# A change to a kernel

A Trainium2 kernel in raw Bass. Each change is traced through the code before it is run; then its result is given, and at the end why.

## The inputs

From the reference program:

~~~python
D_MODEL = 1024
BATCH = 1
SEQ = 256
DEPTH = 2
DEC_BATCH = 8
DEC_SEQ = 4
PAST_LEN = 2048
PAGE_SIZE = 128
CHUNK = 128
A_GROUPS = 8
A_GROUP_DIM = 128
D_A = A_GROUPS * A_GROUP_DIM
D_B = D_MODEL
CONV_W = 31
N_MEM = 256
M_HEADS = 4
M_HEAD_DIM = 256
D_M = M_HEADS * M_HEAD_DIM
PEER_HEADS = 8
PEER_KEY_DIM = 128
PEER_HALF = PEER_KEY_DIM // 2
N_KEYS = 128
N_EXPERTS = N_KEYS * N_KEYS
PEER_TOPK = 16
PEER_BLOCK = 256
EPS = 1e-6
SPLITS = [D_A, 2 * D_A, 2 * D_A + D_B, 2 * D_A + 2 * D_B, 2 * D_A + 2 * D_B + D_M,
          2 * D_A + 2 * D_B + D_M + D_MODEL, 2 * D_A + 2 * D_B + D_M + 2 * D_MODEL]
D_IN = 2 * D_A + 2 * D_B + D_M + 3 * D_MODEL
kernel_name = 'hybrid_sgu_conformer_peer_decoder_step'
_drawn_inputs = setup_inputs
def setup_inputs(seed: int = 0) -> dict:
    key = jax.random.key(seed)
    ks = iter(jax.random.split(key, 40))
    f32 = jnp.float32
    def nrm(shape, scale):
        return jax.random.normal(next(ks), shape, f32) * scale
    def gain(shape):
        return 1.0 + 0.05 * jax.random.normal(next(ks), shape, f32)
    return {
        'x_prompt': nrm((BATCH, SEQ, D_MODEL), 1.0),
        'x_sample': nrm((DEC_BATCH, DEC_SEQ, D_MODEL), 1.0),
        'mem_prompt': nrm((BATCH, N_MEM, D_MODEL), 1.0),
        'cache_mem_k': nrm((DEPTH, DEC_BATCH, N_MEM, M_HEADS, M_HEAD_DIM), 1.0),
        'cache_mem_v': nrm((DEPTH, DEC_BATCH, N_MEM, M_HEADS, M_HEAD_DIM), 1.0),
        'state_conv': nrm((DEPTH, DEC_BATCH, CONV_W - 1, D_B), 0.5),
        'norm_mix_g': gain((DEPTH, D_MODEL)),
        'w_in': nrm((DEPTH, D_MODEL, D_IN), D_MODEL ** -0.5),
        'a_ln_g': gain((DEPTH, D_A)),
        'a_ln_b': nrm((DEPTH, D_A), 0.02),
        'a_ws': nrm((DEPTH, A_GROUPS, CHUNK, CHUNK), 0.5 * CHUNK ** -0.5),
        'a_bs': gain((DEPTH, A_GROUPS, CHUNK)),
        'b_conv_w': nrm((DEPTH, CONV_W, D_B), CONV_W ** -0.5),
        'b_conv_b': nrm((DEPTH, D_B), 0.02),
        'b_ln_g': gain((DEPTH, D_B)),
        'b_ln_b': nrm((DEPTH, D_B), 0.02),
        'mem_norm_g': gain((DEPTH, D_MODEL)),
        'w_mem_k': nrm((DEPTH, D_MODEL, D_M), D_MODEL ** -0.5),
        'w_mem_v': nrm((DEPTH, D_MODEL, D_M), D_MODEL ** -0.5),
        'w_o_a': nrm((DEPTH, D_A, D_MODEL), D_A ** -0.5),
        'w_o_b': nrm((DEPTH, D_B, D_MODEL), D_B ** -0.5),
        'w_o_m': nrm((DEPTH, D_M, D_MODEL), D_M ** -0.5),
        'w_out': nrm((DEPTH, D_MODEL, D_MODEL), 0.5 * D_MODEL ** -0.5),
        'norm_ffn_g': gain((DEPTH, D_MODEL)),
        'peer_wq': nrm((DEPTH, D_MODEL, PEER_HEADS * PEER_KEY_DIM), D_MODEL ** -0.5),
        'peer_keys': nrm((DEPTH, PEER_HEADS, 2, N_KEYS, PEER_HALF), PEER_HALF ** -0.5),
        'peer_u': nrm((DEPTH, N_EXPERTS, D_MODEL), D_MODEL ** -0.5),
        'peer_v': nrm((DEPTH, N_EXPERTS, D_MODEL), (PEER_HEADS * PEER_TOPK) ** -0.5),
        'final_norm_g': gain((D_MODEL,)),
    }
def setup_inputs(seed=0):
    import zlib
    import numpy as np
    out = dict(_drawn_inputs(seed))
    spreads = {}
    factors = {'a_ln_b': 2.787,
     'a_bs': 4.172,
     'b_conv_b': 4.812,
     'b_ln_g': 3.731,
     'b_ln_b': 8.0,
     'norm_ffn_g': 3.812}
    for name, (base, spread) in spreads.items():
        noise = np.random.default_rng([zlib.crc32(name.encode()), seed]).standard_normal(out[name].shape)
        drawn = base * np.exp(spread * noise) if base else spread * noise
        out[name] = __import__('jax').numpy.asarray(drawn.astype(out[name].dtype))
    for name, factor in factors.items():
        out[name] = (out[name] * factor).astype(out[name].dtype)
    return out
~~~

## The kernel

This version passes the check below. Parts that the changes do not touch are left out, as marked.

~~~python
from contextlib import ExitStack
import numpy as np
import concourse.bass as bass
from concourse import mybir
F32 = mybir.dt.float32
U32 = mybir.dt.uint32
ALU = mybir.AluOpType
ACT = mybir.ActivationFunctionType
AX = mybir.AxisListType
P = 128
DEPTH = 2
D = 1024
KB = D // P
T_S = 32
NSEQ, DSEQ = 8, 4
# ... lines 16 to 21 left out
PH, NK, TOPK = 8, 128, 16
# ... lines 23 to 25 left out
COLS = (P, P + T_S)
TB = ((0,), (1, 2))
GROUPS = (4, 5)
STEPS = (8, 10)
# ... lines 30 to 33 left out
SCORE_SLOTS = 10
# ... lines 35 to 39 left out
def items(m):
    if m % 2 == 0:
        kinds = [("glu", 0, 8), ("mk", 0, 1), ("q", 0, 1), ("mk", 1, 2), ("q", 1, 2), ("mk", 2, 3), ("q", 2, 3), ("mk", 3, 4),
# ... lines 43 to 49 stand in the diff
RING = 4
WKIND = [("glu", 8), ("mk", 4), ("mv", 4), ("q", 4), ("va", 4), ("ua", 4), ("mg", 24), ("out", 4), ("wq", 4)]
# ... lines 52 to 56 left out
PER = dict(
    sq=(1, 2), ms=(1, 2), rt=(1, 2), xrow=(1, 2), pe_xt=(2, 3), xnt=(2, 3), head=(1, 1),
    pe_glu=(16, 16), tanh=(8, 8), sig=(8, 8), glu=(8, 8),
    memsq=(1, 0), pe_memsq=(1, 0), memvar=(1, 0), rt_mem=(1, 0), memn=(8, 0), pe_mk=(4, 0), kt=(4, 0), pe_mv=(4, 0), vm=(4, 0),
# ... lines 61 to 81 stand in the diff
    h, across = (3.6, 4.4)[p], (3.5, 4.8)[p]
    kv = 6.9
    def some(name, cost, *numbers):
        return [(f"{name}{i}", cost) for i in numbers]
# ... lines 86 to 92 left out
    if p == 0:
# ... lines 94 to 96 left out
        out += some("va", across, 2, 3) + some("mg", h, 0, 1)
    else:
        out += some("q", h, 0) + S(0) + some("q", h, 1) + S(1) + some("q", h, 2, 3) + T(0) + S(2) + some("va", across, 0)
        out += O(0) + T(1) + S(3) + some("va", across, 1) + O(1) + T(2) + some("va", across, 2) + O(2) + T(3)
# ... lines 101 to 110 stand in the diff
    _at, _place = 0.0, {}
    for _name, _cost in parts(_p):
# ... lines 113 to 122 left out
def emptied(m, name):
    last = TURN[m % 2][name][1]
    kind, i = last.rstrip("0123456789"), int(last[len(last.rstrip("0123456789")):])
    of, k = {"glu": ("glu", i + 1), "mk": ("kt", i + 1), "mv": ("vm", i + 1), "q": ("q", i + 1), "va": ("va", i + 1),
             "ua": ("ua", i + 1), "sg": ("ya", i + 1), "mg": ("mg", i + 1), "out": ("xo", i + 1), "O": ("o", i + 1)}[kind]
# ... lines 128 to 131 left out
def stepper(work):
    head = [next(work, None)]
    def upto(limit):
# ... lines 135 to 141 stand in the diff
            return ctx.enter_context(nc.sbuf_tensor(name, shape, dt))
        def sem(name):
            return ctx.enter_context(nc.semaphore(name))
        S = {name: sem("s_" + name) for name in tuple(PER) + RUN}
# ... lines 146 to 152 stand in the diff
        conv_stored, vn_stored, y_stored = sem("conv_stored"), sem("vn_stored"), sem("y_stored")
        sq_y, ms_y, rt_y = sem("sq_y"), sem("ms_y"), sem("rt_y")
        uv_region = sb("uv", [P, 2 * SLOTS * 2 * D])
# ... lines 156 to 159 left out
        consts = sb("consts", [P, 2 * P + 32 + 16])
        ident, ones = consts[:, 0:P], consts[:, P:2 * P]
        fold = consts[:, 2 * P:2 * P + 32]
        iota16 = consts[:, 2 * P + 32:2 * P + 48]
# ... lines 164 to 170 stand in the diff
        merged_flat = merged[:, :, :].rearrange("p c t -> p (c t)")
        prob = [merged_flat[:, M * i:M * (i + 1)] for i in range(2)]
# ... lines 173 to 184 left out
        sg = sb("sg", [P, 2, COLS[1]])
        rb = sb("rb", [P, COLS[1]])
        taps_s = merged_flat[:, 0:T_S * CONV_W].rearrange("p (n t w) -> p n t w", n=NSEQ, t=DSEQ)
        phase = sb("phase", [P, 4 * D])
        xr = [phase[:, 0:D], phase[0:T_S, D:2 * D]]
# ... lines 190 to 196 stand in the diff
        pqT = phase[:, 0:KB * COLS[1]].rearrange("p (c t) -> p c t", c=KB)
        xnf_s = phase[0:T_S, KB * COLS[1]:KB * COLS[1] + D]
        fing = phase[:, 0:D]
        xnf_p = sb("xnf", [P, D])
        xnf = [xnf_p[:, :], xnf_s]
        xrep = [sb(f"xrep{i}", [P, D]) for i in range(2)]
        scores = sb("scores", [P, SCORE_SLOTS, 256])
# ... lines 204 to 216 left out
        ssq, msq, rt, rstd = (stat[:, 3 * i:3 * i + 3] for i in range(4))
        rsum, rmax, nmax, rinv = (stat[:, 12 + 2 * i:14 + 2 * i] for i in range(4))
        mv = stat[:, 20:26].rearrange("p (t c) -> p t c", t=3)
        bnst = stat[:, 26:38]
        lnv, lrt, lrs = (stat[:, 38 + 2 * i:40 + 2 * i] for i in range(3))
        idx_u = sb("idx_u", [P, 112], U32)
        ids = idx_u[:, 0:32]
        top_i = idx_u[:, 32:64]
        cand_i = idx_u[:, 64:80]
# ... lines 226 to 231 stand in the diff
            n = ITEM[m, kind, i]
            return w_landed[n % RING], 16 * (n // RING + 1)
# ... lines 234 to 237 left out
        def buf(m, kind, i):
            return ring[ITEM[m, kind, i] % RING]
        @block.sync
        def _(sp):
            def load(m, kind, i):
                n = ITEM[m, kind, i]
                l = m // 2
                if n >= RING:
# ... lines 246 to 255 stand in the diff
                else:
                    r = NW * l + WROW[kind, i]
                    sp.dma_start(to, w_in[P * r:P * (r + 1), :]).then_inc(w_landed[n % RING], 16)
            sp.dma_start(x[:, 0], x_in[:, 0]).then_inc(x_landed[0], 16)
            sp.dma_start(consts[:, :], consts_in).then_inc(consts_landed, 16)
            for m in range(PORTIONS):
                l, p = m // 2, m % 2
                rows_l = slice(P * l, P * (l + 1))
                if p == 0:
# ... lines 265 to 272 stand in the diff
                            sp.wait_ge(S["pe_so"], at("pe_so", m, 0))
                        sp.dma_start(ext_s_flat[:, 0:KB * M], mem_in).then_inc(mem_landed, 16)
                        if m == 0:
                            sp.dma_start(x[:, 1], x_in[:, 1]).then_inc(x_landed[1], 16)
                            sp.dma_start(x[0:T_S, 2], x_in[0:T_S, 2]).then_inc(x_landed[2], 16)
                    if p == 1 and n == 0:
                        sp.wait_ge(S["pe_mv"], at("pe_mv", m, 0))
                        sp.dma_start(ext_s_flat, state_in[rows_l, :]).then_inc(state_landed, 16)
                    if p == 1 and n == 4:
# ... lines 282 to 284 left out
                        sp.dma_start(phase[:, 0:2 * D], memk_out[rows_l, :]).then_inc(k_landed, 16)
                        sp.dma_start(phase[:, 2 * D:4 * D], memv_out[rows_l, :]).then_inc(v_landed, 16)
                    load(*it)
                    kind, i = it[1:]
                    if p == 1 and (kind, i) == ("q", 3):
# ... lines 290 to 292 left out
                        sp.dma_start(convs_out[rows_l, :], ext_s_flat).then_inc(conv_stored, 16)
                    if p == 0 and (kind, i) == ("mv", 2):
                        sp.wait_ge(S["kt"], at("kt", m, 4))
                        sp.dma_start(memk_out[rows_l, :], phase[:, 0:2 * D]).then_inc(k_stored, 16)
                    if p == 0 and (kind, i) == ("va", 3):
                        sp.wait_ge(S["vm"], at("vm", m, 4))
                        sp.dma_start(memv_out[rows_l, :], phase[:, 2 * D:4 * D]).then_inc(v_stored, 16)
# ... lines 300 to 312 stand in the diff
            sp.dma_start(y_out[:, 0:D], y_rows_buf[0]).then_inc(y_stored, 16)
            sp.wait_ge(y_rows, 2)
            sp.dma_start(y_out[0:T_S, 2 * D:3 * D], y_rows_buf[2]).then_inc(y_stored, 16)
# ... lines 316 to 320 left out
            sp.wait_ge(vn_stored, DEPTH * 16)
            sp.wait_ge(y_stored, 16 * TILES)
        @block.gpsimd
        def _(pool):
# ... lines 325 to 335 left out
            def mixing(m):
# ... lines 337 to 348 left out
                if p:
# ... lines 350 to 352 left out
                    nc.gpsimd.memset(ext_s_flat[:, 0:256 * NSEQ], 0.0).then_inc(S["seq_zero"], 1)
# ... lines 354 to 369 stand in the diff
                if p:
                    nc.gpsimd.affine_select(out=wsS, in_=wsS, compare_op=ALU.is_ge, fill=0.0, base=0,
                                            pattern=[[0, KB], [1, T_S]], channel_multiplier=-1).then_inc(S["ws_masked"], 1)
# ... lines 373 to 384 left out
        def _(act):
            def A(out, in_, func, name, bias=0.0, scale=1.0, accum=None):
                ins = nc.scalar.activation(out, in_, func, bias=bias, scale=scale, **({} if accum is None else {"accum_out": accum}))
                return ins.then_inc(S[name], 1)
            def mixing(m):
# ... lines 390 to 423 left out
                def mv(i):
# ... lines 425 to 431 left out
                def weigh(h):
                    act.wait_ge(S["nm"], at("nm", m, h + 1))
                    if h >= 2:
                        act.wait_ge(S["pe_pt"], at("pe_pt", m, h - 1))
                    A(prob[h % 2], s_bank[h % 2][:, 0:M], ACT.Exp, "pexp", bias=nmax[:, h % 2:h % 2 + 1], scale=HD ** -0.5,
                      accum=rsum[:, h % 2:h % 2 + 1])
# ... lines 438 to 447 left out
                def va(i):
                    act.wait_ge(S["pe_va"], at("pe_va", m, i + 1))
# ... lines 450 to 459 left out
                    ins.then_inc(S["va"], 1)
# ... lines 461 to 505 left out
                else:
# ... lines 507 to 510 left out
                    weigh(1)
                    yield from q(3)
# ... lines 513 to 521 stand in the diff
                    yield from turned(2)
                    weigh(3)
# ... lines 524 to 535 left out
                act.wait_ge(S["lnv"], at("lnv", m, 1))
# ... lines 537 to 539 left out
                if p:
                    yield place["sv7"]
                    act.wait_ge(S["pe_so"], at("pe_so", m, NSEQ))
# ... lines 543 to 547 left out
                def gates(first, last):
                    for c in range(first, last):
                        yield place[f"mg{c + 1 if c % 8 == 0 else c}"]
                        act.wait_ge(S["pe_proj"], at("pe_proj", m, c + 1))
                        if c >= 2:
                            act.wait_ge(S["mg"], at("mg", m, c - 1))
                        A(sg[:, c % 2, 0:nt], dense(m, f"mg{c}")[:, 0:nt], ACT.Tanh, "gsig", scale=0.5)
                yield from gates(0, 8)
                for i in range(4):
                    yield place[f"ua{i}"]
                    act.wait_ge(S["pe_ua"], at("pe_ua", m, i + 1))
# ... lines 559 to 562 left out
                if p:
                    act.wait_ge(vn_stored, 16 * (l + 1))
# ... lines 565 to 579 left out
                for i, t in enumerate(tiles):
                    r = ROWS[i]
                    act.wait_ge(S["ms_f"], at("ms_f", m, i + 1))
                    A(rt[0:r, t:t + 1], msq[0:r, t:t + 1], ACT.Sqrt, "rt_f")
                yield place["tr2"]
                for i in range(2):
                    act.wait_ge(S["pe_xt2"], at("pe_xt2", m, i + 1))
                    A(xnT[:, 4 * i:4 * i + 4, 0:P], turn[i][:, :].rearrange("p (k t) -> p k t", k=4), ACT.Copy, "xnt2")
                if p:
                    act.wait_ge(S["pe_xt2"], at("pe_xt2", m, 3))
                    A(xnT[:, :, P:P + T_S], turn[2][:, 0:256].rearrange("p (k t) -> p k t", k=8), ACT.Copy, "xnt2")
                def score(k):
                    yield place[f"sc{k}"]
                    n = FIRST[m] + k
# ... lines 594 to 600 stand in the diff
                    A(pqT[:, 2 * i:2 * i + 2, 0:nt], two(turn[i % 3], nt), ACT.Copy, "pq")
                    if i == 1:
                        yield from score(0)
                for k in range(1, STEPS[p]):
                    yield from score(k)
            def repeat_rows(gg, i):
                m, t, _, r0 = GROUP[gg]
                if i == 0:
                    act.wait_ge(S["xfrow"], at("xfrow", m + 1, 0))
# ... lines 610 to 635 left out
            act.wait_ge(consts_landed, 16)
# ... lines 637 to 661 left out
        def _(dve):
            V = nc.vector
            def mixing(m):
# ... lines 665 to 709 left out
                for c in range(KB):
# ... lines 711 to 731 left out
                    if p == 0 and c == 4:
# ... lines 733 to 735 left out
                        for k in range(KB):
                            V.scalar_tensor_tensor(out=memT[:, k], in0=memT[:, k], scalar=g_mem[:, k:k + 1], in1=rb_mem,
                                                   op0=ALU.mult, op1=ALU.mult).then_inc(S["memn"], 1)
                def att_max(h):
                    j = h % 2
                    yield place[f"S{h}"]
                    dve.wait_ge(S["pe_s"], at("pe_s", m, h + 1))
                    V.tensor_reduce(rmax[:, j:j + 1], s_bank[j][:, 0:M], AX.X, ALU.max)
                    dve.drain()
                    V.tensor_scalar(nmax[:, j:j + 1], rmax[:, j:j + 1], -HD ** -0.5, None, ALU.mult).then_inc(S["nm"], 1)
                def att_norm(h):
# ... lines 747 to 749 left out
                    dve.drain()
                    V.tensor_scalar(prob[j], prob[j], rinv[:, j:j + 1], None, ALU.mult).then_inc(S["p"], 1)
# ... lines 752 to 754 left out
                def max_sample(j):
                    dve.wait_ge(S["pe_sk"], at("pe_sk", m, 4 * j + 4))
                    V.tensor_reduce(rmax[:, j:j + 1], s_bank[j][:, 0:M], AX.X, ALU.max)
                    dve.drain()
                    V.tensor_scalar(nmax[:, j:j + 1], rmax[:, j:j + 1], -HD ** -0.5, None, ALU.mult).then_inc(S["nm_s"], 1)
                def norm_sample(j):
                    dve.wait_ge(S["pexp_s"], at("pexp_s", m, j + 1))
                    V.reciprocal(rinv[:, j:j + 1], rsum[:, j:j + 1])
                    dve.drain()
                    V.tensor_scalar(prob[j], prob[j], rinv[:, j:j + 1], None, ALU.mult).then_inc(S["p_s"], 1)
# ... lines 765 to 789 left out
                else:
                    dve.drain()
                    ys = yB[:, :, P:nt]
                    V.tensor_tensor(ys, ys, conv_b.unsqueeze(2).to_broadcast([P, KB, T_S]), ALU.add).then_inc(S["conv_s"], 1)
# ... lines 794 to 799 left out
                    yield from beside("q3", 2)
                    att_norm(1)
# ... lines 802 to 809 stand in the diff
                    att_norm(3)
                    for n in range(5):
# ... lines 812 to 820 left out
                for t in range(1 + p):
                    r = ROWS[t]
                    dve.wait_ge(S["va"], at("va", m, 4))
                    for i in range(2):
                        V.bn_stats(bnst[0:r, 6 * i:6 * i + 6], vn[t][:, 512 * i:512 * (i + 1)])
                    dve.drain()
                    V.bn_aggr(mv[0:r, t], bnst[0:r, :])
                    dve.drain()
# ... lines 829 to 831 left out
                ins.then_inc(S["lnv"], 1)
                if p:
                    yield from beside("sv0", 1)
# ... lines 835 to 846 stand in the diff
                    for c in range(first, last):
                        yield place[f"mg{c + 1 if c % 8 == 0 else c}"]
                        dve.wait_ge(S["pe_proj"], at("pe_proj", m, c + 1))
                        dve.wait_ge(S["gsig"], at("gsig", m, c + 1))
                        gate_c, out = sg[:, c % 2, 0:nt], merged[:, c % KB, 0:nt]
                        own = dense(m, f"mg{c}")[:, 256:256 + nt]
                        if c < KB:
                            V.scalar_tensor_tensor(out=out, in0=gate_c, scalar=1.0, in1=own, op0=ALU.add, op1=ALU.mult).then_inc(S["mg"], 1)
                        else:
                            V.scalar_tensor_tensor(out=gate_c, in0=gate_c, scalar=1.0, in1=own, op0=ALU.add, op1=ALU.mult)
# ... lines 857 to 863 stand in the diff
                    if i == 1:
                        yield from beside("ua3", 2)
                    yield place[f"sg{i}"]
                    conv(2)
                    dve.wait_ge(S["pe_sgu"], at("pe_sgu", m, i + 1))
                    dve.wait_ge(S["ua"], at("ua", m, i + 1))
                    u = yMA[:, 2 * i:2 * i + 2, 0:nt]
                    V.tensor_tensor(u, u, two(dense(m, f"sg{i}"), nt), ALU.mult).then_inc(S["ya"], 1)
# ... lines 872 to 875 left out
                V.scalar_tensor_tensor(out=yB[:, :, 0:nt], in0=s_bank[0][:, 0:nt].unsqueeze(1).to_broadcast([P, KB, nt]), scalar=-1.0 / D,
                                       in1=yB[:, :, 0:nt], op0=ALU.mult, op1=ALU.add).then_inc(S["cd"], 1)
# ... lines 878 to 880 left out
                V.tensor_scalar(rb[:, 0:nt], t_bank[:, 0:nt], 1.0 / D, EPS, ALU.mult, ALU.add).then_inc(S["cvar"], 1)
                dve.wait_ge(S["rt_c"], at("rt_c", m, 1))
                V.reciprocal(rb[:, 0:nt], rb[:, 0:nt])
                dve.drain()
                V.tensor_tensor(yB[:, :, 0:nt], yB[:, :, 0:nt], rb[:, 0:nt].unsqueeze(1).to_broadcast([P, KB, nt]), ALU.mult).then_inc(S["cn"], 1)
                yield from gated(13, 24, 0)
                for i in range(4):
                    yield place[f"out{i}"]
                    dve.wait_ge(S["pe_out"], at("pe_out", m, i + 1))
                    xs, got = x[:, p, 256 * i:256 * (i + 1)], dense(m, f"out{i}")
                    ins = V.scalar_tensor_tensor(out=xs, in0=got[:, 0:256], scalar=0.5, in1=xs, op0=ALU.mult, op1=ALU.add)
                    if p:
                        for g in range(4):
                            xs = x[0:T_S, 2, 256 * i + 64 * g:256 * i + 64 * (g + 1)]
                            ins = V.scalar_tensor_tensor(out=xs, in0=got[32 * g:32 * (g + 1), 256:320], scalar=0.5, in1=xs,
                                                         op0=ALU.mult, op1=ALU.add)
                    ins.then_inc(S["xo"], 1)
                for i, t in enumerate(tiles):
# ... lines 899 to 912 stand in the diff
                dve.drain()
                V.max_index(idx[:, 0:8], vals[:, 0:8], src)
                V.match_replace(scratch, vals[:, 0:8], src, NEG)
                dve.drain()
                V.max(vals[:, 8:16], scratch)
                dve.drain()
                V.max_index(idx[:, 8:16], vals[:, 8:16], scratch)
            def pick_half(s, half):
                if half == 0:
                    m = next(i for i in range(PORTIONS) if s < FIRST[i + 1])
                    dve.wait_ge(S["score"], at("score", m, s - FIRST[m] + 1))
                    dve.drain()
                top16(top_v[:, 16 * half:16 * half + 16], top_i[:, 16 * half:16 * half + 16],
                      scores[:, s % SCORE_SLOTS, NK * half:NK * (half + 1)], rest[:, NK * half:NK * (half + 1)])
            def pick_pairs():
                dve.drain()
# ... lines 929 to 931 left out
                dve.drain()
                top16(cand_v, cand_i, cand, rest)
                dve.drain()
                V.tensor_scalar(ncmax, cand_v[:, 0:1], -1.0, None, ALU.mult).then_inc(S["cmax"], 1)
            def pick_experts(s, l):
                V.tensor_scalar(ab_u[:, 0:16], cand_i, 4, None, ALU.logical_shift_right)
                V.tensor_scalar(ab_u[:, 16:32], cand_i, 15, None, ALU.bitwise_and)
                dve.drain()
                V.tensor_copy(ab_f, ab_u)
                dve.drain()
# ... lines 942 to 944 left out
                dve.drain()
                for half in range(2):
                    part = oh3[:, 16 * half:16 * half + 16]
                    V.tensor_tensor(part, part, top_if[:, 16 * half:16 * half + 16].unsqueeze(1).to_broadcast([P, 16, 16]), ALU.mult)
                dve.drain()
                V.tensor_reduce(pick_k, oh3, AX.X, ALU.add)
                dve.drain()
                V.scalar_tensor_tensor(out=eid_f, in0=pick_k[:, 0:16], scalar=float(NK), in1=pick_k[:, 16:32], op0=ALU.mult, op1=ALU.add)
                dve.drain()
                V.tensor_scalar(ids[:, 16 * (s % 2):16 * (s % 2) + 16], eid_f, float(NEXP * l), None, ALU.add).then_inc(S["ids"], 1)
            def gates(s):
                dve.wait_ge(S["gexp"], s + 1)
                V.reciprocal(grec, gsum)
                dve.drain()
                V.tensor_scalar(gate[:, 16 * (s % 2):16 * (s % 2) + 16], gexp, grec, None, ALU.mult)
                dve.drain()
# ... lines 961 to 1043 left out
        def _(pe):
            MM = nc.tensor.matmul
# ... lines 1046 to 1073 left out
            def mixing(m):
# ... lines 1075 to 1107 left out
                def mv(i):
# ... lines 1109 to 1153 left out
                def va(i):
# ... lines 1155 to 1254 left out
                def project(c, branch):
                    down(dense(m, f"mg{c}")[:, 256:256 + nt], weights(m, "mg", c), 1, lambda k: branch[:, k, 0:nt]).then_inc(S["pe_proj"], 1)
                def gated(first, last, branch):
                    for c in range(first, last):
                        yield place[f"mg{c}"]
                        gate(c)
                        project(c, branch)
# ... lines 1262 to 1272 left out
                pe.wait_ge(S["o"], at("o", m, 4))
                if p:
# ... lines 1275 to 1281 stand in the diff
                    for b in range(2):
                        ins = down(out[:, 256 * b:256 * b + nt], w, b, tokens)
                    ins.then_inc(S["pe_ua"], 1)
                def spatial(i):
                    yield place[f"sg{i}"]
                    if i == 0:
                        pe.wait_ge(S["ln_done"], at("ln_done", m, 1 + p))
                        pe.wait_ge(S["ws_masked"], at("ws_masked", m, 1 + p))
                    out = bank_for(f"sg{i}")
# ... lines 1291 to 1303 stand in the diff
                yield from ua(2)
                yield from spatial(0)
                yield from ua(3)
# ... lines 1307 to 1336 left out
                for i in range(4):
                    yield place[f"out{i}"]
                    w, out = weights(m, "out", i), bank_for(f"out{i}")
                    if i == 0:
                        pe.wait_ge(S["mg"], at("mg", m, 24))
                    ins = across(out[:, 0:256], lambda k: merged[:, k, 0:P], w)
# ... lines 1343 to 1348 stand in the diff
                def score(k):
                    yield place[f"sc{k}"]
                    if k == 0:
                        pe.wait_ge(*landed(m, "keys", 0))
# ... lines 1353 to 1363 stand in the diff
                    if i == 0:
                        pe.wait_ge(S["xnt2"], at("xnt2", m, 2 + p))
# ... lines 1366 to 1370 left out
                    ins.then_inc(S["pe_wq"], 1)
# ... lines 1372 to 1389 left out
            pe.wait_ge(consts_landed, 16)
# ... lines 1391 to 1397 left out
def kernel(**inputs):
    import concourse.bacc as bacc
    from concourse.bass_utils import run_bass_kernel_spmd
    I = {k: np.asarray(v) for k, v in inputs.items()}
    L = DEPTH
# ... lines 1403 to 1414 left out
    for l in range(L):
        w = cols(I["w_in"][l])
        part = [w[:, :, D * i:D * (i + 1)] for i in range(8)]
# ... lines 1418 to 1421 left out
        tiles = blocks(part[3], part[2])
# ... lines 1423 to 1426 left out
        wl.append(np.stack(tiles))
    wall = np.stack(wl)
    def chan(a):
# ... lines 1430 to 1452 stand in the diff
    outs = {
        "y_out": (P, 3 * D), "memk_out": (L * P, 2 * D), "memv_out": (L * P, 2 * D), "convp_out": (L * P, KB * PAST),
        "convs_out": (L * P, KB * NSEQ * (PAST + DSEQ)), "vn_out": (L * T_S, D),
# ... lines 1456 to 1468 left out
    vn = r["vn_out"].reshape(L, NSEQ, DSEQ, D)
    return tuple(np.ascontiguousarray(a) for a in (y_prompt, y_sample, mk, mvv, cp, cs, vn))
~~~

## The check

Each version is built for the chip and then run in the instruction-level simulator with its race detector on. The run must end, and the outputs must be finite and agree with the reference within bounds. A version can fail by a data race, a semaphore race, a deadlock, NaN or inf, wrong values, a read of memory that it has not written, or a refusal by the build. The simulator fills memory that was never written with NaN and refuses most reads of bytes that still belong to an earlier tile.

## Change 1, to the kernel above

~~~diff
--- before.py
+++ after.py
@@ -43,7 +43,7 @@
                  ("mv", 0, 1), ("q", 3, 4), ("mv", 1, 4), ("va", 0, 4)]
     else:
         kinds = [("glu", 0, 8), ("q", 0, 4), ("va", 0, 3), ("ck", 0, 8), ("va", 3, 4), ("cv", 0, 8)]
-    kinds += [("mg", 0, 8), ("ua", 0, 4), ("mg", 8, 24), ("out", 0, 4), ("ffn", 0, 1), ("wq", 0, 2), ("keys", 0, 1), ("wq", 2, 4)]
+    kinds += [("mg", 0, 8), ("ua", 0, 4), ("mg", 8, 24), ("out", 0, 4), ("wq", 0, 2), ("keys", 0, 1), ("wq", 2, 4)]
     return [(m, k, i) for k, a, b in kinds for i in range(a, b)]
 ITEMS = [it for m in range(PORTIONS) for it in items(m)]
 ITEM = {it: n for n, it in enumerate(ITEMS)}
@@ -61,21 +61,20 @@
     pe_q=(4, 4), q=(4, 4), pe_s=(4, 4), nm=(4, 4), pexp=(4, 4), p=(4, 4), pe_pt=(4, 4), pt=(4, 4), pe_o=(4, 4), o=(4, 4),
     conv_s=(0, 1), seq_zero=(0, 1), qz=(0, 1), pe_sk=(0, 8), nm_s=(0, 2), pexp_s=(0, 2), p_s=(0, 2), pe_pts=(0, 2),
     pz=(0, 2), pe_so=(0, 8), osel=(0, 1), pe_ot=(0, 1), o_s=(0, 1),
-    pe_va=(4, 4), va=(4, 4), lnv=(1, 1), rt_ln=(1, 2), ln_norm=(1, 2), ln_g=(1, 2), ln_done=(1, 2),
+    pe_va=(4, 4), va=(4, 4), lnv=(1, 1), rt_ln=(1, 2), pe_lng=(1, 1), ln_g=(1, 2), pe_lnb=(1, 1), ln_done=(1, 2),
     pe_ua=(4, 4), ua=(4, 4), ws_masked=(1, 2), pe_sgu=(4, 4), ya=(4, 4),
     conv=(1, 1), pe_csum=(1, 1), cd=(1, 1), csq=(1, 1), pe_csq=(1, 1), cvar=(1, 1), rt_c=(1, 1), cn=(1, 1), yb=(8, 8),
     pe_proj=(24, 24), gsig=(24, 24), mg=(24, 24), pe_out=(4, 4), xo=(4, 4),
-    sq_f=(1, 2), ms_f=(1, 2), rt_f=(1, 2), xfrow=(1, 2), pe_xt2=(2, 3), xnt2=(2, 3),
+    pe_ffn=(1, 1), sq_f=(1, 2), ms_f=(1, 2), rt_f=(1, 2), xfrow=(1, 2), pe_xt2=(2, 3), xnt2=(2, 3),
     pe_wq=(4, 4), pq=(4, 4), pe_sc=STEPS, score=STEPS,
 )
 RUN = ("ids", "cmax", "gexp", "scaled", "dots", "gel", "diag", "v_used", "xrep", "xadd")
 def at(name, m, k):
     return sum(PER[name][i % 2] for i in range(m)) + k
 def freed(m, kind, i):
-    nt = len(TB[m % 2])
     name, k = {"glu": ("pe_glu", 2 * i + 2), "mk": ("pe_mk", i + 1), "mv": ("pe_mv", i + 1), "q": ("pe_q", i + 1),
                "ck": ("pe_sk", i + 1), "va": ("pe_va", i + 1), "cv": ("pe_so", i + 1), "mg": ("pe_proj", i + 1),
-               "ua": ("pe_ua", i + 1), "out": ("pe_out", i + 1), "ffn": ("xfrow", nt), "wq": ("pe_wq", i + 1),
+               "ua": ("pe_ua", i + 1), "out": ("pe_out", i + 1), "wq": ("pe_wq", i + 1),
                "keys": ("pe_sc", STEPS[m % 2])}[kind]
     return name, at(name, m, k)
 def parts(p):
@@ -101,10 +100,10 @@
         out += some("sk", 2.5, 0, 1, 2) + O(3) + some("sk", 2.5, 3, 4, 5, 6, 7) + some("pts", 0.8, 0) + some("va", across, 3)
         out += some("sv", 2.5, 0, 1) + some("pts", 0.8, 1) + some("sv", 2.5, 2, 3, 4, 5, 6, 7)
         out += some("mg", h / 2, 0) + [("ot", 0.8)] + some("mg", 3 * h / 2, 1)
-    out += some("mg", h, *range(2, 8)) + some("ua", h, 0, 1, 2) + some("sg", 2.5, 0)
+    out += some("mg", h, 2) + [("lng", 1.8)] + some("mg", h, 3, 4) + [("lnb", 1.8)] + some("mg", h, 5, 6, 7) + some("ua", h, 0, 1, 2) + some("sg", 2.5, 0)
     out += some("ua", h, 3) + some("sg", 2.5, 1, 2, 3) + some("mg", h, 8, 9) + [("csum", 3)] + some("mg", h, 10, 11, 12) + [("csq", 3)]
     out += some("mg", h, *range(13, 24)) + some("out", across, *range(4))
-    out += [("tr2", 12)] + some("wq", h, 0, 1) + some("sc", 1, 0) + some("wq", h, 2, 3) + some("sc", 1, *range(1, STEPS[p]))
+    out += [("ffn", 1.8), ("tr2", 11)] + some("wq", h, 0, 1) + some("sc", 1, 0) + some("wq", h, 2, 3) + some("sc", 1, *range(1, STEPS[p]))
     return out
 PLACE = []
 for _p in range(2):
@@ -135,7 +134,7 @@
         while head[0] is not None and head[0] <= limit:
             head[0] = next(work, None)
     return upto
-def build(nc, x_in, consts_in, mem_in, cache_in, state_in, w_in, small_in, rows_in, ffn_in, fing_in, ws_in, wss_in, bs_in,
+def build(nc, x_in, consts_in, mem_in, cache_in, state_in, w_in, small_in, vecs_in, fing_in, ws_in, wss_in,
           keys_in, uv_in, y_out, memk_out, memv_out, convp_out, convs_out, vn_out):
     with ExitStack() as ctx:
         def sb(name, shape, dt=F32):
@@ -146,7 +145,7 @@
         w_landed = [sem(f"w_landed{i}") for i in range(RING)]
         uv_landed = [sem(f"uv_landed{i}") for i in range(SLOTS)]
         x_landed = [sem(f"x_landed{t}") for t in range(TILES)]
-        consts_landed, small_landed, rows_landed = sem("consts_landed"), sem("small_landed"), sem("rows_landed")
+        consts_landed, small_landed = sem("consts_landed"), sem("small_landed")
         mem_landed, state_landed, ws_landed = sem("mem_landed"), sem("state_landed"), sem("ws_landed")
         k_stored, v_stored, k_landed, v_landed = sem("k_stored"), sem("v_stored"), sem("k_landed"), sem("v_landed")
         fing_landed, y_rows = sem("fing_landed"), sem("y_rows")
@@ -164,7 +163,8 @@
         small = sb("small", [P, KB * CONV_W + 5 * KB])
         wconv = small[:, 0:KB * CONV_W].rearrange("p (c w) -> p c w", c=KB)
         g_mix, g_mem, conv_b, bln_g, bln_b = (small[:, KB * (CONV_W + i):KB * (CONV_W + i + 1)] for i in range(5))
-        bs8 = sb("bs8", [KB, P])
+        vecs = sb("vecs", [P, P])
+        BS, LN_G, LN_B, FFN_G = (slice(32 * i, 32 * i + KB) for i in range(4))
         def feature(name):
             return sb(name, [P, KB, COLS[1]])
         xnT, yMA, yB, merged = feature("xnT"), feature("yMA"), feature("yB"), feature("merged")
@@ -190,7 +190,6 @@
         kT = phase[:, 0:2 * D].rearrange("p (c t) -> p c t", c=KB)
         vmem = phase[:, 2 * D:4 * D].rearrange("p (m d) -> p m d", m=2)
         vn = [phase[:, 0:D], phase[0:T_S, D:2 * D]]
-        a_ln_g, a_ln_b = phase[:, 2 * D:3 * D], phase[:, 3 * D:4 * D]
         wsT = phase[:, 2 * D:3 * D].rearrange("p (g t) -> p g t", g=KB)
         wsS = phase[0:T_S, 3 * D:3 * D + KB * T_S].rearrange("p (g t) -> p g t", g=KB)
         csq = phase[:, 0:KB * COLS[1]].rearrange("p (c t) -> p c t", c=KB)
@@ -226,6 +225,7 @@
         ab_u = idx_u[:, 80:112]
         bank = [ctx.enter_context(nc.psum_tensor(f"bank{i}", [P, 512], F32)) for i in range(8)]
         vbank, turn, s_bank, t_bank = bank[0:2], bank[2:5], bank[5:7], bank[7]
+        score_bank = (s_bank, (t_bank, turn[1]))
         block = ctx.enter_context(nc.Block())
         ROWS = (P, T_S)
         def landed(m, kind, i):
@@ -246,10 +246,8 @@
                     name, k = freed(*ITEMS[n - RING])
                     sp.wait_ge(S[name], k)
                 to = ring[n % RING]
-                if kind == "ffn":
-                    sp.dma_start(to[:, 0:D], ffn_in[P * l:P * (l + 1), :]).then_inc(w_landed[n % RING], 16)
-                elif kind == "keys":
-                    sp.dma_start(to, keys_in[P * l:P * (l + 1), :]).then_inc(w_landed[n % RING], 16)
+                if kind == "keys":
+                    sp.dma_start(to[:, 0:D], keys_in[P * l:P * (l + 1), :]).then_inc(w_landed[n % RING], 16)
                 elif kind in ("ck", "cv"):
                     r = 2 * NSEQ * l + (NSEQ if kind == "cv" else 0) + i
                     sp.dma_start(to, cache_in[P * r:P * (r + 1), :]).then_inc(w_landed[n % RING], 16)
@@ -265,8 +263,9 @@
                     if m:
                         sp.wait_ge(S["yb"], at("yb", m, 0))
                         sp.wait_ge(S["pe_sgu"], at("pe_sgu", m, 0))
+                        sp.wait_ge(S["pe_ffn"], at("pe_ffn", m, 0))
                     sp.dma_start(small[:, :], small_in[rows_l, :]).then_inc(small_landed, 16)
-                    sp.dma_start(bs8[:, :], bs_in[KB * l:KB * (l + 1), :]).then_inc(small_landed, 16)
+                    sp.dma_start(vecs[:, :], vecs_in[rows_l, :]).then_inc(small_landed, 16)
                 for n, it in enumerate(items(m)):
                     if p == 0 and n == 4:
                         if m:
@@ -300,13 +299,12 @@
                     if (kind, i) == (("mg", 2), ("ck", 5))[p]:
                         sp.wait_ge(S["pe_o"], at("pe_o", m, 4))
                         sp.wait_ge(v_stored, 16 * (l + 1))
-                        sp.dma_start(phase[:, 2 * D:4 * D], rows_in[rows_l, :]).then_inc(rows_landed, 16)
-                    if (kind, i) == ("ua", 1):
-                        sp.wait_ge(S["ln_done"], at("ln_done", m, 1 + p))
                         sp.dma_start(wsT, ws_in[rows_l, :].rearrange("p (g t) -> p g t", g=KB)).then_inc(ws_landed, 16)
                         if p:
                             sp.dma_start(wsS, wss_in[T_S * l:T_S * (l + 1), :].rearrange("p (g t) -> p g t", g=KB)).then_inc(ws_landed, 16)
-                            sp.dma_start(vn_out[T_S * l:T_S * (l + 1), :], vn[1]).then_inc(vn_stored, 16)
+                    if p and (kind, i) == ("ua", 1):
+                        sp.wait_ge(S["ln_done"], at("ln_done", m, 2))
+                        sp.dma_start(vn_out[T_S * l:T_S * (l + 1), :], vn[1]).then_inc(vn_stored, 16)
             sp.wait_ge(S["pe_sc"], at("pe_sc", PORTIONS, 0))
             sp.dma_start(fing, fing_in).then_inc(fing_landed, 16)
             sp.wait_ge(y_rows, 1)
@@ -354,16 +352,7 @@
                     pool.wait_ge(S["seq_zero"], at("seq_zero", m, 1))
                     pool.wait_ge(S["q"], at("q", m, 4))
                     nc.gpsimd.tensor_copy(seqz_own, yMA[:, :, P:P + T_S].rearrange("p b (n t) -> p n b t", n=NSEQ)).then_inc(S["qz"], 1)
-                for t in range(1 + p):
-                    r = ROWS[t]
-                    yield place[f"mg{2 * t + 4 - 3 * p}"]
-                    pool.wait_ge(rows_landed, 16 * (m + 1))
-                    pool.wait_ge(S["ln_norm"], at("ln_norm", m, t + 1))
-                    nc.gpsimd.tensor_tensor(vn[t], vn[t], a_ln_g[0:r], ALU.mult).then_inc(S["ln_g"], 1)
-                    yield place[f"mg{2 * t + 5 - 3 * p}"]
-                    pool.wait_ge(S["ln_g"], at("ln_g", m, t + 1))
-                    nc.gpsimd.tensor_tensor(vn[t], vn[t], a_ln_b[0:r], ALU.add).then_inc(S["ln_done"], 1)
-                yield place["ua1"]
+                yield place["mg3"]
                 pool.wait_ge(ws_landed, 48 * l + (48 if p else 16))
                 nc.gpsimd.affine_select(out=wsT, in_=wsT, compare_op=ALU.is_ge, fill=0.0, base=0,
                                         pattern=[[0, KB], [1, P]], channel_multiplier=-1).then_inc(S["ws_masked"], 1)
@@ -513,9 +502,9 @@
                     yield from turned(0)
                     yield from mixed(0)
                     yield from turned(1)
+                    weigh(2)
                     yield place["S3"]
                     va(0)
-                    weigh(2)
                     yield place["va1"]
                     va(1)
                     yield from mixed(1)
@@ -594,7 +583,9 @@
                     act.wait_ge(S["pe_sc"], at("pe_sc", m, k + 1))
                     if n >= SCORE_SLOTS:
                         act.wait_ge(S["cmax"], n - SCORE_SLOTS + 1)
-                    A(scores[:, n % SCORE_SLOTS], s_bank[k % 2][:, 0:256], ACT.Copy, "score")
+                    for b in range(2):
+                        ins = nc.scalar.activation(scores[:, n % SCORE_SLOTS, NK * b:NK * (b + 1)], score_bank[k % 2][b][:, 0:NK], ACT.Copy)
+                    ins.then_inc(S["score"], 1)
                 for i in range(4):
                     yield place[f"wq{i}"]
                     act.wait_ge(S["pe_wq"], at("pe_wq", m, i + 1))
@@ -802,8 +793,8 @@
                     yield from att_max(2)
                     yield from beside("va0", 2)
                     yield from beside("T1", 1)
+                    yield from att_max(3)
                     att_norm(2)
-                    yield from att_max(3)
                     yield from beside("va1", 2)
                     yield from beside("T2", 1)
                     yield from beside("va2", 2)
@@ -835,12 +826,6 @@
                     norm_sample(1)
                 for n in range(1, 4 * p):
                     yield from beside(f"sv{n}", 2)
-                for t in range(1 + p):
-                    r = ROWS[t]
-                    dve.wait_ge(S["rt_ln"], at("rt_ln", m, t + 1))
-                    V.reciprocal(lrs[0:r, t:t + 1], lrt[0:r, t:t + 1])
-                    dve.drain()
-                    V.tensor_scalar(vn[t], vn[t], mv[0:r, t, 0:1], lrs[0:r, t:t + 1], ALU.subtract, ALU.mult).then_inc(S["ln_norm"], 1)
                 for n in range(4, 8 * p):
                     yield from beside(f"sv{n}", 1)
                 def gated(first, last, taps):
@@ -857,7 +842,31 @@
                             dve.drain()
                             V.tensor_tensor(out, out, gate_c, ALU.add).then_inc(S["mg"], 1)
                         conv(taps)
-                yield from gated(0, 8, 2)
+                def halves(row, n):
+                    return row[:, 512 * n:512 * (n + 1)]
+                yield from gated(0, 3, 2)
+                yield place["lng"]
+                for t in range(1 + p):
+                    r = ROWS[t]
+                    dve.wait_ge(S["rt_ln"], at("rt_ln", m, t + 1))
+                    V.reciprocal(lrs[0:r, t:t + 1], lrt[0:r, t:t + 1])
+                dve.wait_ge(S["pe_lng"], at("pe_lng", m, 1))
+                for t in range(1 + p):
+                    r = ROWS[t]
+                    for n in range(2):
+                        ins = V.scalar_tensor_tensor(out=halves(vn[t], n), in0=halves(vn[t], n), scalar=mv[0:r, t, 0:1],
+                                                     in1=s_bank[n][0:r, :], op0=ALU.subtract, op1=ALU.mult)
+                    ins.then_inc(S["ln_g"], 1)
+                yield from gated(3, 5, 2)
+                yield place["lnb"]
+                dve.wait_ge(S["pe_lnb"], at("pe_lnb", m, 1))
+                for t in range(1 + p):
+                    r = ROWS[t]
+                    for n in range(2):
+                        ins = V.scalar_tensor_tensor(out=halves(vn[t], n), in0=halves(vn[t], n), scalar=lrs[0:r, t:t + 1],
+                                                     in1=s_bank[n][0:r, :], op0=ALU.mult, op1=ALU.add)
+                    ins.then_inc(S["ln_done"], 1)
+                yield from gated(5, 8, 2)
                 for i in range(3):
                     yield from beside(f"ua{i}", 2)
                 for i in range(4):
@@ -899,14 +908,16 @@
                     r = ROWS[i]
                     dve.wait_ge(S["sq_f"], at("sq_f", m, i + 1))
                     V.tensor_scalar(msq[0:r, t:t + 1], ssq[0:r, t:t + 1], 1.0 / D, EPS, ALU.mult, ALU.add).then_inc(S["ms_f"], 1)
-                dve.wait_ge(*landed(m, "ffn", 0))
+                dve.wait_ge(S["pe_ffn"], at("pe_ffn", m, 1))
                 for i, t in enumerate(tiles):
                     r = ROWS[i]
                     dve.wait_ge(S["rt_f"], at("rt_f", m, i + 1))
                     V.reciprocal(rstd[0:r, t:t + 1], rt[0:r, t:t + 1])
                     dve.drain()
-                    V.scalar_tensor_tensor(out=xnf[i], in0=x[0:r, t], scalar=rstd[0:r, t:t + 1], in1=buf(m, "ffn", 0)[0:r, 0:D],
-                                           op0=ALU.mult, op1=ALU.mult).then_inc(S["xfrow"], 1)
+                    for n in range(2):
+                        ins = V.scalar_tensor_tensor(out=halves(xnf[i], n), in0=halves(x[0:r, t], n), scalar=rstd[0:r, t:t + 1],
+                                                     in1=s_bank[n][0:r, :], op0=ALU.mult, op1=ALU.mult)
+                    ins.then_inc(S["xfrow"], 1)
                 yield place["end"]
             def top16(vals, idx, src, scratch):
                 V.max(vals[:, 0:8], src)
@@ -1275,7 +1286,22 @@
                     pe.wait_ge(S["o_s"], at("o_s", m, 1))
                 project(0, yMA)
                 project(1, yMA)
-                yield from gated(2, 8, yMA)
+                def spread(rows, name):
+                    for n in range(2):
+                        for g in range(4):
+                            k = rows.start + 4 * n + g
+                            ins = MM(s_bank[n][:, P * g:P * (g + 1)], ident[rows, k:k + 1].to_broadcast([KB, P]), vecs[rows, :],
+                                     start=True, stop=True)
+                    ins.then_inc(S[name], 1)
+                yield from gated(2, 3, yMA)
+                yield place["lng"]
+                pe.wait_ge(small_landed, 32 * (l + 1))
+                spread(LN_G, "pe_lng")
+                yield from gated(3, 5, yMA)
+                yield place["lnb"]
+                pe.wait_ge(S["ln_g"], at("ln_g", m, 1 + p))
+                spread(LN_B, "pe_lnb")
+                yield from gated(5, 8, yMA)
                 def ua(i):
                     yield place[f"ua{i}"]
                     w, out = weights(m, "ua", i), bank_for(f"ua{i}")
@@ -1291,13 +1317,13 @@
                     for b in range(2):
                         g, a = 2 * i + b, 256 * b
                         ch = slice(P * g, P * (g + 1))
-                        row_g = ident[0:KB, g:g + 1].to_broadcast([KB, P])
+                        row_g = ident[BS, g:g + 1].to_broadcast([KB, P])
                         MM(out[:, a:a + P], vn[0][:, ch], wsT[:, g], start=True, stop=False)
-                        ins = MM(out[:, a:a + P], row_g, bs8[:, :], start=False, stop=True)
+                        ins = MM(out[:, a:a + P], row_g, vecs[BS, :], start=False, stop=True)
                         if p:
                             MM(out[:, a + P:a + nt], vn[1][:, ch], wsS[:, g], start=True, stop=False)
                             ins = MM(out[:, a + P:a + nt].rearrange("p (n t) -> p n t", n=NSEQ), row_g,
-                                     bs8[:, 0:DSEQ].unsqueeze(1).to_broadcast([KB, NSEQ, DSEQ]), start=False, stop=True)
+                                     vecs[BS, 0:DSEQ].unsqueeze(1).to_broadcast([KB, NSEQ, DSEQ]), start=False, stop=True)
                     ins.then_inc(S["pe_sgu"], 1)
                 yield from ua(0)
                 yield from ua(1)
@@ -1343,6 +1369,8 @@
                     if p:
                         ins = across_sample(out, lambda k: merged[:, k, P:nt], w)
                     ins.then_inc(S["pe_out"], 1)
+                yield place["ffn"]
+                spread(FFN_G, "pe_ffn")
                 yield place["tr2"]
                 pe.wait_ge(S["xo"], at("xo", m, 4))
                 transposes(xnf[0], xnf[1], "pe_xt2", m, "xfrow")
@@ -1353,11 +1381,14 @@
                     pe.wait_ge(S["pq"], at("pq", m, 2 if k == 0 else 4))
                     if k >= 2:
                         pe.wait_ge(S["score"], at("score", m, k - 1))
-                    keys = buf(m, "keys", 0).rearrange("p (h n) -> p h n", h=PH)
+                    keys = buf(m, "keys", 0)[:, 0:D].rearrange("p (h n) -> p h n", h=PH)
                     a = GROUP[(FIRST[m] + k) // 2][2]
                     for i in range(4):
                         h = 4 * (k % 2) + i
-                        ins = MM(s_bank[k % 2][32 * i:32 * (i + 1), 0:256], pqT[:, h, a:a + 32], keys[:, h], start=True, stop=True)
+                        for b in range(2):
+                            part = slice(64 * b, 64 * (b + 1))
+                            ins = MM(score_bank[k % 2][b][32 * i:32 * (i + 1), 0:NK], pqT[part, h, a:a + 32], keys[part, h],
+                                     start=True, stop=True)
                     ins.then_inc(S["pe_sc"], 1)
                 for i in range(4):
                     yield place[f"wq{i}"]
@@ -1430,23 +1461,19 @@
         return a.reshape(L, KB, P).transpose(0, 2, 1)
     wc = I["b_conv_w"].reshape(L, CONV_W, KB, P).transpose(0, 3, 2, 1).reshape(L, P, -1)
     small = np.concatenate([wc] + [chan(I[n]) for n in ("norm_mix_g", "mem_norm_g", "b_conv_b", "b_ln_g", "b_ln_b")], axis=2)
-    rows = np.concatenate([I["a_ln_g"], I["a_ln_b"]], axis=1)
-    rows = np.broadcast_to(rows[:, None], (L, P, 2 * D))
-    ffn = np.broadcast_to(I["norm_ffn_g"][:, None], (L, P, D))
+    vecs = np.stack([I["a_bs"], *(I[n].reshape(L, KB, P) for n in ("a_ln_g", "a_ln_b", "norm_ffn_g"))], axis=1)
+    vecs = np.concatenate([vecs, np.zeros((L, 4, 32 - KB, P), vecs.dtype)], axis=2)
     fing = np.broadcast_to(I["final_norm_g"][None], (P, D))
     ws = I["a_ws"].transpose(0, 3, 1, 2)
     wss = np.zeros((L, NSEQ, DSEQ, KB, NSEQ, DSEQ), ws.dtype)
     for n in range(NSEQ):
         wss[:, n, :, :, n, :] = ws[:, :DSEQ, :, :DSEQ]
-    kt = I["peer_keys"].transpose(0, 2, 4, 1, 3)
-    keys = np.zeros((L, 2, 64, PH, 2, NK), kt.dtype)
-    for half in range(2):
-        keys[:, half, :, :, half, :] = kt[:, half]
+    keys = I["peer_keys"].transpose(0, 2, 4, 1, 3)
     arrays = {
         "x_in": x_rows.reshape(P, TILES, D), "consts_in": consts, "mem_in": memT, "cache_in": cache.reshape(-1, 2 * D),
         "state_in": state.reshape(L * P, -1), "w_in": wall.reshape(L * NW * P, -1), "small_in": small.reshape(L * P, -1),
-        "rows_in": rows.reshape(L * P, -1), "ffn_in": ffn.reshape(L * P, -1), "fing_in": fing, "ws_in": ws.reshape(L * P, -1),
-        "wss_in": wss.reshape(L * T_S, -1), "bs_in": I["a_bs"].reshape(L * KB, P), "keys_in": keys.reshape(L * P, -1),
+        "vecs_in": vecs.reshape(L * P, P), "fing_in": fing, "ws_in": ws.reshape(L * P, -1),
+        "wss_in": wss.reshape(L * T_S, -1), "keys_in": keys.reshape(L * P, -1),
         "uv_in": np.concatenate([I["peer_u"], I["peer_v"]], axis=2).reshape(-1, 2 * D),
     }
     arrays = {k: np.ascontiguousarray(a) for k, a in arrays.items()}
~~~

### Trace

1. Hunks in order.
   - `items`/`freed`: the `ffn` item goes, and `nt` with it.
   - `PER`: `ln_norm` out; `pe_lng`, `pe_lnb`, `pe_ffn` in.
   - `parts`: places `lng`, `lnb`, `ffn`.
   - Build arguments: `vecs_in` replaces `rows_in`, `ffn_in`, `bs_in`.
   - SBUF: `vecs` [128,128] replaces `bs8`; `a_ln_g`/`a_ln_b` leave `phase`. New `score_bank = (s_bank, (t_bank, turn[1]))`.
   - SP: keys fill half a slot; a `pe_ffn` wait is added; `wsT`/`wsS` load earlier; `vn_out` is stored alone.
   - Pool: the norm gain and bias ops are removed; the mask moves to `mg3`.
   - ACT: `weigh(2)` moves before `va(0)`; `score` becomes two copies.
   - DVE: `att_max(3)` before `att_norm(2)`; layer norm is split over `lng`/`lnb`; the ffn gain comes from `s_bank`.
   - PE: `spread`, bias rows through `BS`, scores as two K=64 matmuls.
   - Host: `vecs` and compact `keys`.

2. Host layout. `vecs` stacks to (2,4,8,128), pads to (2,4,32,128) and flattens to 256 rows. Blocks start at 0, 32, 64, 96, as in `BS, LN_G, LN_B, FFN_G`. In `spread`, `k = rows.start + 4 * n + g`, so the stationary operand is 1 only in row 4n+g. Column 128g+t of `s_bank[n]` gets value 128(4n+g)+t = 512n+128g+t, which is what `halves(row, n)` expects. Last trip: n=1, g=3 gives row 7, columns 384:512. Correct.

3. Legality of `spread`. K=8 starts at 32, 64 or 96, all row positions the Trainium skill's TensorE page allows. N=128 lies in one bank. Do four `start=True` groups in one bank destroy each other? The PSUM page says the flag clears bits, not data, and nothing accumulates here. All groups of one call use one row tile. Closed.

4. Vecs lifetime. Two DMAs still add 32 per layer to `small_landed`; PE waits `32 * (l + 1)` before `lng`. Layer 1 overwrites after `yb`, `pe_sgu`, and `pe_ffn` at count `at("pe_ffn", 2, 0)` = 2. LN reads precede `pe_sgu` on PE. Can that wait deadlock? At m=2 SP has issued every item of m=1, so PE reaches the second `ffn` without any m=2 load.

5. `s_bank` at `lng`. For p=0, the last earlier readers are the softmax exps; PE has waited `o` at 4, downstream of them. For p=1, PE waited `o_s` before `project(0)`. The printed `csum` place also puts `s_bank[0]` to use between mg items, so the dense rotation does not visibly need it; `bank_for` is left out, while `turn` is a separate triple. At `lnb` PE waits `ln_g` at `1 + p`, set after both halves of each tile are read. The next writer is `csum`, after `spatial(0)` waited `ln_done`. Ordered.

6. DVE dependencies. `reciprocal(lrs)` has no drain after it. Is it read stale? The first reader is the `lnb` operation. The chain is the later DVE `ln_g` increment, PE wait, `pe_lnb`, DVE wait; DVE is strict FIFO, so the reciprocal is covered. The same chain orders the in-place `vn` rewrite. `mv` was drained and fed `lnv` long before. Arithmetic: (v-mean)*g, then *rstd+b. Each operation has one PSUM input and one SBUF tensor, so the one-PSUM-input limit holds.

7. `ws` load. `wsT` covers `phase` 2048:3072 and `wsS` 3072:3328 on 32 partitions. It issues where `rows_in` wrote all of 2048:4096, behind `pe_o` 4 and `v_stored`. `vn` sits in 0:2048, so LN does not overlap. Counts: p=0 waits 48l+16; p=1 waits 48l+48 after 16+32 arrive. PE waits `ws_masked`. The lost `ln_done` wait guarded only the old gain rows; `vn_out` keeps its own `ln_done` at 2. ACT still waits `vn_stored`.

8. ACT/DVE reorder in p=1. PE places run T0, S2, va0, O0, T1, S3, va1, O1, T2. ACT now does turned(1), weigh(2), va(0). `weigh(2)` needs `nm` 3 from `att_max(2)` and `pe_pt` 1; neither needs va(0). DVE does max(2), max(3), norm(2). `att_max(3)` needs S3, which sits before T2 on PE and needs neither `p` 3 nor `pexp` 3. `turned(2)` needs T2, hence `p` 3, after `att_norm(2)`, whose `pexp` 3 ACT has already issued. No cycle. `rmax`/`nmax` columns are 0 and 1 for heads 2 and 3, so the swap does not overwrite head 2's value. `rsum` column 0 was consumed by `att_norm(0)` earlier in DVE order.

9. FFN gain. Before `spread(FFN_G)`, `s_bank[0]` was last read by the `cd` operation, upstream of `csq` and `cn`; `s_bank[1]` by `lnb`. DVE waits `pe_ffn`, writes both halves, then increments `xfrow`. PE's `transposes(..., "xfrow")` precedes sc0, so score 0 overwrites after those reads.

10. Scores. k=0 writes `s_bank`; k=1 writes `t_bank` and `turn[1]`. Does `turn[1]` still hold wq1 or xt2? k=1 waits `pq` 4, after ACT copied everything from `turn`; wq3 itself uses `turn[0]`. `t_bank` was read at `cvar`, upstream of the gated projections. k=2 waits `score` 1; k=7 or 9 waits 6 or 8: right parity each time. Row tile 0 writes only bank b=0 of the pair and row tile 64 only b=1, so different row tiles never share a bank. Output partitions 32i with K=64 are allowed starts.

11. Score data. `keys` is (2,64,8,128) per layer: 128 rows by 1024, matching `to[:, 0:D]`. The dropped zero blocks contributed nothing. ACT fills 0:128 and 128:256, then increments once, in FIFO order, matching `score=STEPS`. The `cmax` wait stands before both copies.

12. Next portion. `turn[1]` is now read by ACT until the last odd score, where before it was free after `pq`. The next transposes wait on rows derived from `sq` and `rt`, which ACT issues in `mixing(m + 1)` behind those copies. The driver and `transposes` body are left out, but the ACT generator ends with the scores. Expert work uses bank lines not shown; `t_bank` is already taken by mixing's csq, concurrent with it.

13. Ring. With `ffn` gone, wq3 reuses wq0's slot, glu0 wq1's and glu1 the keys slot, guarded by `pe_sc` at `STEPS`. `ITEM` and `landed` recompute. `vecs` takes the same 512 bytes per partition as `bs8`.

14. Weighing: no fault is found in the printed lines. The riskiest new access is the score pair in `t_bank`/`turn[1]`, closed by `pe.wait_ge(S["pq"], ... 4)` and, across portions, by ACT order. The remaining doubt lies in the omitted bank and driver lines. The forecast is a pass.

Verdict before the run: it passes the check (chance of passing: 84 in 100).

### Result

The version passed the check. It also gave the right result on a Trainium2 chip.

## Why change 1 passed

A near version failed with a data race:

~~~text
PsumBankConflict: PSUM bank conflict (core 0): PE WRITE(bank5) and the earlier PE WRITE(bank5) both use PSUM bank 5, partitions 0-31, and nothing orders them: the earlier instruction is PE instruction #977 and engine PE is only synchronized with PE instructions through #976. PSUM collision: two Tensor Engine matmuls from different row tiles (stationary operands at SBUF partitions 0 and 64, tiling mode 64x32) write the same PSUM bank quadrant (partitions 0-31 and 0-31) without ordering. The PE array runs different row tiles of one tiling mode concurrently; on trn2 this is NRT error 1004 (PSUM_COLLISION) at 4 or more fp32 columns per matmul and silently wrong sums at 1-2 columns.
[cut]
~~~

From that version to this one:

~~~diff
--- before.py
+++ after.py
@@ -226,4 +226,5 @@
         bank = [ctx.enter_context(nc.psum_tensor(f"bank{i}", [P, 512], F32)) for i in range(8)]
         vbank, turn, s_bank, t_bank = bank[0:2], bank[2:5], bank[5:7], bank[7]
+        score_bank = (s_bank, (t_bank, turn[1]))
         block = ctx.enter_context(nc.Block())
         ROWS = (P, T_S)
@@ -502,7 +503,7 @@
                     yield from mixed(0)
                     yield from turned(1)
+                    weigh(2)
                     yield place["S3"]
                     va(0)
-                    weigh(2)
                     yield place["va1"]
                     va(1)
@@ -583,5 +584,7 @@
                     if n >= SCORE_SLOTS:
                         act.wait_ge(S["cmax"], n - SCORE_SLOTS + 1)
-                    A(scores[:, n % SCORE_SLOTS], s_bank[k % 2][:, 0:256], ACT.Copy, "score")
+                    for b in range(2):
+                        ins = nc.scalar.activation(scores[:, n % SCORE_SLOTS, NK * b:NK * (b + 1)], score_bank[k % 2][b][:, 0:NK], ACT.Copy)
+                    ins.then_inc(S["score"], 1)
                 for i in range(4):
                     yield place[f"wq{i}"]
@@ -791,6 +794,6 @@
                     yield from beside("va0", 2)
                     yield from beside("T1", 1)
+                    yield from att_max(3)
                     att_norm(2)
-                    yield from att_max(3)
                     yield from beside("va1", 2)
                     yield from beside("T2", 1)
@@ -1385,5 +1388,5 @@
                         for b in range(2):
                             part = slice(64 * b, 64 * (b + 1))
-                            ins = MM(s_bank[k % 2][32 * i:32 * (i + 1), NK * b:NK * (b + 1)], pqT[part, h, a:a + 32], keys[part, h],
+                            ins = MM(score_bank[k % 2][b][32 * i:32 * (i + 1), 0:NK], pqT[part, h, a:a + 32], keys[part, h],
                                      start=True, stop=True)
                     ins.then_inc(S["pe_sc"], 1)
~~~

The easiest place to break is the score step. The change splits one K=128 matmul per head into two K=64 matmuls. Their stationary operands, `pqT[part, h, a:a + 32]`, start at SBUF partitions 0 and 64, so they are different row tiles, and no wait stands between them.

The PSUM page and the message give the same deciding rule: matmuls from different row tiles of one tiling mode may not write one PSUM bank quadrant unordered; disjoint columns do not help, as the near version shows.

The near version wrote `s_bank[k % 2][32 * i:32 * (i + 1), NK * b:NK * (b + 1)]`. For i=0 and even k, b=0 and b=1 both wrote bank 5, partitions 0-31. That fits the message: bank 5, stationary operands at partitions 0 and 64, mode 64x32. The loop trip is likely, since the message gives only instruction #977.

This version writes `score_bank[k % 2][b]`, with `score_bank = (s_bank, (t_bank, turn[1]))`. Even k uses banks 5 and 6, odd k banks 7 and 3, so b=0 and b=1 never share a bank. ACT reads each half from its own bank and increments `score` after the second copy. PE reuses a pair only after `pe.wait_ge(S["score"], at("score", m, k - 1))`. The first use of `turn[1]` comes behind `pq` at 4.

The trace in hindsight. The forecast was right. Step 10 decided it: "Row tile 0 writes only bank b=0 of the pair and row tile 64 only b=1" is the property the near version lacked. Step 14 closes the pair with the `pq` wait, which guards the reuse of `turn[1]`; the separation itself comes from the bank index in step 10.

The counts 2 for `pe_ffn`, 48l+16 and 48l+48 for `ws_landed`, and the ring reuse in step 13 recount correctly.

Steps 5 and 12 leaned on left-out lines: `bank_for`, the `transposes` body, the driver and the banks of the expert work. The pass shows no conflict there in the simulated run, and the chip run gave the right result.

To carry over. When a K=128 matmul is split into two K=64 matmuls at partitions 0 and 64 with no wait between them, check that the two row tiles write different PSUM banks, since disjoint columns of one bank still collide; then check the readers and waits of each newly borrowed bank.
